# A change to a kernel

A Trainium2 kernel in raw Bass for eight cores. Each change is traced through the code before it is run; then its result is given, and at the end why.

## The inputs

From the reference program:

~~~python
D_MODEL = 1024
BATCH = 2
SEQ = 8192
DEPTH = 1
N_Q_HEADS = 8
N_KV_HEADS = 2
HEAD_DIM = 64
ATTN_WIDTH = N_Q_HEADS * HEAD_DIM
KV_WIDTH = N_KV_HEADS * HEAD_DIM
WINDOW = 128
BLOCK = 128
GMLP_GROUPS = 8
GMLP_GROUP_DIM = 64
GMLP_WIDTH = GMLP_GROUPS * GMLP_GROUP_DIM
CHUNK = 128
MIX_WIDTH = ATTN_WIDTH + GMLP_WIDTH
IN_WIDTH = ATTN_WIDTH + 2 * KV_WIDTH + 2 * GMLP_WIDTH
D_FF = 2816
FFN_RES = 0.5
EPS = 1e-6
def setup_inputs(seed: int = 0) -> dict:
    key = jax.random.key(seed)
    ks = jax.random.split(key, 24)
    f32 = jnp.float32
    L = DEPTH
    def nrm(k, shape, scale):
        return jax.random.normal(k, shape, f32) * scale
    def gain(k, n):
        return 1.0 + 0.02 * jax.random.normal(k, (L, n), f32)
    return {
        "x": jax.random.normal(ks[0], (BATCH, SEQ, D_MODEL), f32),
        "ffn1_norm_g": gain(ks[1], D_MODEL),
        "ffn1_w_gate": nrm(ks[2], (L, D_MODEL, D_FF), D_MODEL ** -0.5),
        "ffn1_w_up": nrm(ks[3], (L, D_MODEL, D_FF), D_MODEL ** -0.5),
        "ffn1_w_down": nrm(ks[4], (L, D_FF, D_MODEL), D_FF ** -0.5),
        "mix_norm_g": gain(ks[5], D_MODEL),
        "w_in": nrm(ks[6], (L, D_MODEL, IN_WIDTH), D_MODEL ** -0.5),
        "b_in": nrm(ks[7], (L, IN_WIDTH), 0.02),
        "attn_sinks": nrm(ks[8], (L, N_Q_HEADS), 1.0),
        "gmlp_ln_g": gain(ks[9], GMLP_WIDTH),
        "gmlp_ln_b": nrm(ks[10], (L, GMLP_WIDTH), 0.02),
        "gmlp_w_s": nrm(ks[11], (L, GMLP_GROUPS, CHUNK, CHUNK), CHUNK ** -0.5),
        "gmlp_b_s": 1.0 + nrm(ks[12], (L, GMLP_GROUPS, CHUNK), 0.02),
        "attn_out_norm_g": gain(ks[13], ATTN_WIDTH),
        "gmlp_out_norm_g": gain(ks[14], GMLP_WIDTH),
        "w_out": nrm(ks[15], (L, MIX_WIDTH, D_MODEL), MIX_WIDTH ** -0.5),
        "b_out": nrm(ks[16], (L, D_MODEL), 0.02),
        "ffn2_norm_g": gain(ks[17], D_MODEL),
        "ffn2_w_gate": nrm(ks[18], (L, D_MODEL, D_FF), D_MODEL ** -0.5),
        "ffn2_w_up": nrm(ks[19], (L, D_MODEL, D_FF), D_MODEL ** -0.5),
        "ffn2_w_down": nrm(ks[20], (L, D_FF, D_MODEL), D_FF ** -0.5),
        "final_norm_g": 1.0 + 0.02 * jax.random.normal(ks[21], (D_MODEL,), f32),
    }
~~~

## The kernel

This version passes the check below. Parts that the changes do not touch are left out, as marked.

~~~python
import contextlib
import numpy as np
import concourse.bass as bass
import concourse.mybir as mybir
from concourse.bass_utils import run_bass_kernel_spmd
F32 = mybir.dt.float32
BF16 = mybir.dt.bfloat16
U16 = mybir.dt.uint16
AF = mybir.ActivationFunctionType
ALU = mybir.AluOpType
AX = mybir.AxisListType
EPS = 1e-6
# ... lines 13 to 18 stand in the diff
PASS_TILES = [["a0", "a1", "a2"], [2, 3], [0, 1], [2, 3]]
PASS_COL = [0, 1152, 128, 1152]
class Queue:
    def __init__(self, h):
        self.h = h
        self.passed = {}
    def wait_ge(self, sem, val):
        if val > self.passed.get(sem.name, 0):
            self.passed[sem.name] = val
            self.h.wait_ge(sem, val)
def attention(slots, t, base):
    for i in range(4):
        n = 4 * t + i
        for half in range(2):
# ... lines 33 to 47 stand in the diff
    if p == 1:
        slots[0] += [("sq", ("nm", "h"), 0)]
        slots[1] += [("st", ("nm", "h"), 0), ("sq", ("nm", "h"), 1)]
        slots[2] += [("st", ("nm", "h"), 1)]
        base = 2
    slots[base] += [("sq", ("nm", t0), 0)]
    slots[base + 1] += [("st", ("nm", t0), 0), ("sq", ("nm", t0), 1)]
    slots[base + 2] += [("st", ("nm", t0), 1)] + ([("rs", ("nm", "h"))] if p == 1 else []) + [("rs", ("nm", t0))]
    if p == 1:
        slots[base + 3] += [("ap", ("nm", "h")), ("k", "h"), ("v", "h")]
    slots[base + 3] += [("ap", ("nm", t0), 0)]
    slots[base + 4] += [("ap", ("nm", t0), 1)]
# ... lines 60 to 68 stand in the diff
    slots[b + 3] += [("ap", ("nm", t1), 1)]
    projections(slots, t1, b + 4)
    attention(slots, t1, b + 7)
# ... lines 72 to 78 stand in the diff
        slots[c + 3] += [("ap", key, 0)]
        slots[c + 4] += [("ap", key, 1)]
    return slots
def whole_norm(key):
    n = len(NORM_PARTS(key))
    return ([[("sq", key, 0)]] + [[("st", key, i), ("sq", key, i + 1)] for i in range(n - 1)]
            + [[("st", key, n - 1), ("rs", key)], [("ap", key)]])
def NORM_PARTS(key):
    if key[0] == "y":
        return [range(0, 4), range(4, 8)]
    if key[0] == "n1" and key[1] in ("a0", "a1", "a2") or key[0] == "nf" and key[1] in ("3a", "3b"):
        return [range(r, r + 1) for r in range(8)]
    return [range(0, 4), range(4, 8)]
def ffn_groups(p, second):
    out = []
    for lf in range(11 * second, 11 * second + 11):
        out += [("up", p, lf, t) for t in PASS_TILES[p]]
# ... lines 96 to 101 stand in the diff
    out = []
    done = 0
    for i, g in enumerate(groups):
        upto = (i + 1) * len(slots) // len(groups)
        for s in slots[done:upto]:
            out += s
        done = upto
        out.append(g)
    return out
def flat(slots):
    return [step for s in slots for step in s]
def build_order():
# ... lines 114 to 121 stand in the diff
    order += woven(down_groups(0, 1), whole_norm(("n1", 2)) + whole_norm(("n1", 3)))
    for p, t0, t1 in ((1, 0, 1), (2, 2, 3)):
        groups = ffn_groups(p, 0) + down_groups(p, 0) + ffn_groups(p, 1) + down_groups(p, 1)
        for steps, group in zip(mixer_slots(p, t0, t1), groups, strict=True):
            order += steps + [group]
    order += woven(ffn_groups(3, 0) + down_groups(3, 0) + ffn_groups(3, 1),
                   whole_norm(("nf", 0)) + whole_norm(("nf", 1)))
    order += [("dn", 3, 1, dm, 2) for dm in range(8)]
    order += woven([("dn", 3, 1, dm, "3a") for dm in range(8)], whole_norm(("nf", 2)))
    tail = whole_norm(("nf", "3a"))
    order += woven([("dn", 3, 1, dm, "3b") for dm in range(8)], tail)
    order += flat(whole_norm(("nf", "3b")))
    return order
def build_program():
# ... lines 136 to 145 left out
    brow_d = dram("brow", [1, 512])
    bvrep_d = dram("bvrep", [128, 128])
    wsT_d = dram("wsT", [128, 8, 128])
    bsrep_d = dram("bsrep", [128, 4, 128])
    tri_d = dram("tri", [128, 3, 128])
# ... lines 151 to 154 left out
    def sb(name, shape, dt):
        return es.enter_context(nc.sbuf_tensor(name, shape, dt))
    x_sb = sb("x_sb", [128, 8, 2048], F32)
    h_sb = sb("h_sb", [128, 8, 1152], BF16)
    a_sb = sb("a_sb", [128, 11, 1152], BF16)
    wf_sb = sb("wf_sb", [128, NWF, 2816], BF16)
    wm_sb = sb("wm_sb", [128, NWM, 2048], BF16)
    hm_sb = sb("hm_sb", [128, 8, 512], BF16)
    q_sb = sb("q_sb", [128, 4, 512], BF16)
    u_sb = sb("u_sb", [128, 4, 512], BF16)
    gz_sb = sb("gz_sb", [128, 4, 512], BF16)
    yr_sb = sb("yr_sb", [128, 2, 8, 128], F32)
    p_sb = sb("p_sb", [128, 2, 8, 129], F32)
    pn_sb = sb("pn_sb", [128, 8, 128], BF16)
    pc_sb = sb("pc_sb", [128, 2, 8, 128], BF16)
    kT_sb = sb("kT_sb", [128, NT], BF16)
    v_sb = sb("v_sb", [128, 17, 128], BF16)
    sq_sb = sb("sq_sb", [128, 4, 512], BF16)
    rs_sb = sb("rs_sb", [128, 2, 512], F32)
    silu_sb = sb("silu_sb", [128, 2, 512], BF16)
    cvec_sb = sb("cvec_sb", [128, NCV], F32)
    ws_sb = sb("ws_sb", [128, 8, 128], BF16)
    bp_sb = sb("bp_sb", [128, 4, 128], F32)
    tri_sb = sb("tri_sb", [128, 3, 128], BF16)
    far_sb = sb("far_sb", [128, 128], F32)
    pick_sb = sb("pick_sb", [128, 128], U16)
    brow_sb = sb("brow_sb", [128, 512], BF16)
    bvrep_sb = sb("bvrep_sb", [128, 128], F32)
# ... lines 183 to 191 stand in the diff
    mv_sb = sb("mv_sb", [128, 4, 2], F32)
    lrs_sb = sb("lrs_sb", [128, 4], F32)
    psf = [es.enter_context(nc.psum_tensor(f"psf{i}", [128, 512], F32)) for i in range(4)]
    ps_s = es.enter_context(nc.psum_tensor("ps_s", [128, 2, 512], F32))
    psm = [ps_s[:, 0, :], ps_s[:, 1, :]]
# ... lines 197 to 203 stand in the diff
    p_gate, p_up, p_dn, p_st, p_bp = [semaphore(n) for n in ("p_gate", "p_up", "p_dn", "p_st", "p_bp")]
    p_k, p_v, p_q, p_u, p_z = [semaphore(n) for n in ("p_k", "p_v", "p_q", "p_u", "p_z")]
    p_s, p_t, p_pv, p_gm, p_wo = [semaphore(n) for n in ("p_s", "p_t", "p_pv", "p_gm", "p_wo")]
    a_sq, a_ln, a_rs, a_silu, a_k = [semaphore(n) for n in ("a_sq", "a_ln", "a_rs", "a_silu", "a_k")]
    a_q, a_z, a_u, a_lv = [semaphore(n) for n in ("a_q", "a_z", "a_u", "a_lv")]
# ... lines 209 to 222 stand in the diff
    NO, per_kind = {}, {}
    for step in ORDER:
        per_kind[step[0]] = per_kind.get(step[0], 0) + 1
        assert step not in NO, step
        NO[step] = per_kind[step[0]]
    PLACE = {step: i for i, step in enumerate(ORDER)}
    SQ_SLOT, SQ_AFTER = {}, {}
    ring, taken = 0, [0, 0, 0, 0]
    for step in ORDER:
        if step[0] == "sq":
            key, part = step[1], step[2]
            wide = key[0] != "y" and len(NORM_PARTS(key)) == 2
            if wide:
                ring = 0
            slots = [0, 1, 2, 3] if wide else [ring]
            SQ_SLOT[key, part] = slots[0]
            SQ_AFTER[key, part] = max(taken[s] for s in slots)
# ... lines 240 to 245 stand in the diff
            rows = AP_ROWS(step)
            if step[1][0] == "y":
# ... lines 248 to 255 stand in the diff
        e0, n = TILE[t]
        most = []
        for step in ORDER:
            if step[0] == "dn" and step[1] == p and step[2] == second:
                f0, m = TILE[step[4]]
                if f0 < e0 + n and e0 < f0 + m:
                    most.append((step[3], NO[step]))
        return [max(c for d, c in most if d == r) for r in range(8)]
    X_READY = {}
    for key in RS_KEYS:
        if key[0] == "nm":
            X_READY[key] = x_done(1 if key[1] in (2, 3) else 0, 1, key[1])
        elif key[0] == "n2":
# ... lines 269 to 271 left out
    def unit_of(step):
        if step[0] == "up":
            return ("wu", step[1], step[2])
        if step[0] == "dn":
            return ("wd", step[1], step[2], step[3] // 2)
        if step[0] in ("k", "v"):
# ... lines 278 to 280 left out
        if step[0] in ("u", "q"):
# ... lines 282 to 287 left out
    for step in ORDER:
        u = unit_of(step)
        if u:
            USERS.setdefault(u, []).append(step)
    DONE_BY = {"up": p_up, "dn": p_dn, "k": p_k, "v": p_v, "z": p_z, "u": p_u, "q": p_q, "wo": p_wo}
# ... lines 293 to 297 left out
    for u, users in USERS.items():
# ... lines 299 to 309 left out
        after = [held[pl] for pl in places if pl in held]
        LANDED[u] = []
        for pl in places:
            fills[pl] = fills.get(pl, 0) + 1
            LANDED[u].append((pl, 16 * fills[pl]))
            held[pl] = users[-1]
        LOADS.append((max([PLACE[s] for s in after], default=-1), PLACE[users[0]], u, after))
    LOADS.sort(key=lambda l: (l[0], l[1]))
    BANK = {}
    xTv = xT_d.rearrange("(c p) t -> p c t", p=128)
    def x_pieces(t):
        e0, n = TILE[t]
        if e0 >= 128:
            return [(0, n, x_sb[:, :, e0 - 128:e0 - 128 + n])]
        out = [(0, 128, xh)]
        if n > 128:
            out.append((128, n, x_sb[:, :, 0:n - 128]))
        return out
    def program_sp(sp):
        for i in range(4):
            sp.h.dma_start(out=x_sb[:, 2 * i:2 * i + 2, 0:256],
                           in_=xTv[:, 2 * i:2 * i + 2, 128:384]).then_inc(x_in[f"a0_{i}"], 16)
# ... lines 332 to 340 stand in the diff
        sp.h.dma_start(out=far_sb[:, :], in_=far_d).then_inc(c_far, 16)
        sp.h.dma_start(out=pick_sb[:, :], in_=pick_d).then_inc(c_pick, 16)
        sp.h.dma_start(out=bvrep_sb[:, :], in_=bvrep_d).then_inc(c_bv, 16)
        sp.h.dma_start(out=sink_sb[:, :, :], in_=sink_d).then_inc(c_sink, 16)
        for t in (2, 3):
            e0, n = TILE[t]
            sp.wait_ge(p_up, 18 + 12 * (t - 2))
            sp.h.dma_start(out=x_sb[:, :, e0 - 128:e0 - 128 + n], in_=xTv[:, :, e0:e0 + n]).then_inc(x_in[str(t)], 16)
        outs = 0
        for key in RS_KEYS:
            if key[0] == "nf":
                e0, n = TILE[key[1]]
# ... lines 353 to 362 stand in the diff
                return [wup_d[PASS_FFN[u[1]]][u[2]]]
            if u[0] == "wd":
                src = wdn_d[PASS_FFN[u[1]]][4 * u[2] + u[3]]
                if len(UNIT_SLOT[u]) == 2:
                    return [src[:, 0:2048], src[:, 2048:2816]]
                return [src]
# ... lines 369 to 377 left out
        def load(u):
            for (ring, s), src in zip(UNIT_SLOT[u], unit_pieces(u)):
                w = src.shape[-1]
                if ring == "f":
                    pool.h.dma_start(out=wf_sb[:, s, 0:w], in_=src).then_inc(wf_in[s], 16)
                else:
                    pool.h.dma_start(out=wm_sb[:, s, 0:w], in_=src).then_inc(wm_in[s], 16)
        def divided(step):
            n = step[1]
            pool.wait_ge(d_rd, n + 1)
            if n:
                pool.wait_ge(p_t, n)
            pool.h.tensor_tensor(pn_sb[:, :, :], p_sb[:, n % 2, :, 0:128],
# ... lines 391 to 396 stand in the diff
            i = RS_NO[key]
            y = yr_sb[:, n % 2, :, :]
            pool.wait_ge(c_cvec, 16)
            pool.wait_ge(a_rs, i + 1)
            pool.h.tensor_tensor(y, y, cvec_sb[:, GA:GA + 8].unsqueeze(2).to_broadcast([128, 8, 128]),
                                 ALU.mult).then_inc(g_yg, 1)
            pool.wait_ge(g_yg, n + 1)
            c0 = (n % 4) * 128
            pool.h.tensor_tensor(hm_sb[:, :, c0:c0 + 128].rearrange("p (a c) t -> p a c t", a=2),
                                 y.rearrange("p (a c) t -> p a c t", a=2),
                                 rs_sb[:, i % 2, 0:256].rearrange("p (a t) -> p a t", a=2).unsqueeze(2)
                                 .to_broadcast([128, 2, 4, 128]), ALU.mult).then_inc(g_ap, 1)
        do = {"N": divided, "ap": ap}
        firsts = [l for l in LOADS if l[0] < 0 and l[2][0] == "wu"]
# ... lines 411 to 425 stand in the diff
            while later and later[0][0] == i:
                _, _, u, after = later.pop(0)
# ... lines 428 to 433 stand in the diff
    def program_pe(pe):
        free = {}
        turn = {"f": 0, "m": 0}
        def take(bank, key):
            if bank in free:
# ... lines 439 to 449 left out
        def landed(u):
            for (ring, s), count in LANDED[u]:
                pe.wait_ge((wf_in if ring == "f" else wm_in)[s], count)
            return UNIT_SLOT[u][0][1]
        def up(step):
            _, p, lf, t = step
            e0, n = TILE[t]
            c0 = e0 - PASS_COL[p]
# ... lines 458 to 460 left out
            key = ("n1" if PASS_FFN[p] == 0 else "n2", t)
            bg, pg = next_f(("gate", g))
            for d in range(8):
                pe.wait_ge(*AP_DONE[key][d])
                m = pe.h.matmul(pg[:, 0:n], w[:, 0, d, :], h_sb[:, d, c0:c0 + n], start=d == 0, stop=d == 7)
            m.then_inc(p_gate, 1)
            bu, pu = next_f(("up", g))
            for d in range(8):
                m = pe.h.matmul(pu[:, 0:n], w[:, 1, d, :], h_sb[:, d, c0:c0 + n], start=d == 0, stop=d == 7)
            m.then_inc(p_up, 1)
            free[bg] = (a_silu, g)
            free[bu] = (d_a, g)
        def dn(step):
            _, p, second, dm, t = step
            e0, n = TILE[t]
            c0 = e0 - PASS_COL[p]
# ... lines 477 to 483 left out
            b, po = next_f(("dn", NO[step]))
            whole = t if t in PASS_TILES[p] else 3
            for l in range(11):
                pe.wait_ge(d_a, NO["up", p, 11 * second + l, whole])
                m = pe.h.matmul(po[:, 0:n], w[:, l, k * 128:(k + 1) * 128], a_sb[:, l, c0:c0 + n],
# ... lines 489 to 491 left out
        def st(step):
            _, key, part = step
            i = RS_NO[key]
            parts = NORM_PARTS(key)
            if part == 0:
                b, pq = next_m(("norm", i))
                open_norm[i] = b
            pq = BANK["norm", i]
# ... lines 500 to 506 stand in the diff
                last = True
# ... lines 508 to 514 stand in the diff
                last = part == len(parts) - 1
            m.then_inc(p_st, 1)
            if last:
                free[open_norm.pop(i)] = (a_ln, i + 1)
        open_norm = {}
        def bp(step):
            pe.wait_ge(d_con, 6)
            b, pr = next_m(("bp", 0))
            b2, pr2 = next_m(("bp", 1))
            for g in range(8):
                m = pe.h.matmul((pr, pr2)[g // 4][:, (g % 4) * 128:(g % 4 + 1) * 128], ones_sb[:, :], ws_sb[:, g, :],
                                start=True, stop=True)
            m.then_inc(p_bp, 1)
            free[b] = (d_bp, 8)
            free[b2] = (d_bp, 8)
        def normed(t):
            pe.wait_ge(*AP_DONE["nm", t][7])
        def k(step):
            t = step[1]
# ... lines 534 to 542 stand in the diff
        def v(step):
            t = step[1]
            n = TILE[t][1]
            s = landed(unit_of(step))
            w = wm_sb[:, s, 1024:2048].rearrange("p (c w) -> p c w", c=8)
            normed(t)
# ... lines 549 to 555 left out
        def z(step):
            _, t, pair = step
            landed(unit_of(step))
            pe.wait_ge(c_brow, 16)
            for i in range(2):
# ... lines 561 to 565 left out
                pe.h.matmul(pz[:, 0:512], ones_sb[:, :], brow_sb[:, :], start=False, stop=True).then_inc(p_z, 1)
                free[b] = (a_z, 4 * t + j + 1)
        def u(step):
            _, t, pair = step
# ... lines 570 to 577 left out
        def q(step):
            _, t, pair = step
# ... lines 580 to 587 left out
        def scores(step):
            _, n, half = step
            t, j = divmod(n, 4)
            take(4, ("s", n, half))
            take(5, ("s", n, half))
            pe.wait_ge(a_q, 2 * NO["q", t, half])
            pe.wait_ge(a_k, NO["k", t])
            for hh in range(2):
                for g in range(2):
                    gsl = slice(g * 64, (g + 1) * 64)
                    m = pe.h.matmul(ps_s[:, g, hh * 256:(hh + 1) * 256], q_sb[gsl, 2 * half + hh, j * 128:(j + 1) * 128],
                                    kT_sb[gsl, n * 128:(n + 2) * 128], start=True, stop=True)
            m.then_inc(p_s, 1)
            free[4] = (d_sc, NO[step])
            free[5] = (d_sc, NO[step])
        def turned(step):
# ... lines 604 to 606 left out
            pe.wait_ge(g_pn, n + 1)
            pe.wait_ge(c_tri, 16)
            for hd in range(8):
                half, g, r = hd // 4, hd // 2 % 2, hd % 2
                at = 4 * g + 2 * half + r
                m = pe.h.transpose(pt[:, at * 128:(at + 1) * 128], pn_sb[:, hd, :], tri_sb[:, 2, :])
# ... lines 613 to 626 left out
        def gm(step):
            n = step[1]
            b, pm = next_m(("gm", n))
            pm3 = pm.rearrange("p (c t) -> p c t", c=4)
            pe.wait_ge(d_vn, n + 1)
            for c in range(4):
                for gi in range(2):
                    g = 2 * c + gi
                    m = pe.h.matmul(pm3[gi * 64:(gi + 1) * 64, c, :], gz_sb[:, n % 4, g * 64:(g + 1) * 64], ws_sb[:, g, :],
# ... lines 636 to 638 left out
        def wo(step):
            _, t, dm = step
# ... lines 641 to 643 left out
            pe.wait_ge(*AP_DONE["y", 4 * t + 3][7])
# ... lines 645 to 648 left out
            free[b] = (d_wo, NO[step])
        do = {"up": up, "dn": dn, "st": st, "bp": bp, "k": k, "v": v, "z": z, "u": u, "q": q, "S": scores,
              "T": turned, "PV": weighted, "gm": gm, "wo": wo}
        pe.wait_ge(d_con, 2)
        for step in ORDER:
            if step[0] in do:
                do[step[0]](step)
# ... lines 656 to 661 stand in the diff
            if key[0] == "y":
                n = key[1]
                if part == 0:
                    act.wait_ge(a_y, n + 1)
                else:
                    act.wait_ge(d_yg, n + 1)
                src = yr_sb[:, n % 2, 4 * part:4 * part + 4, :].rearrange("p k t -> p (k t)")
                act.h.activation(sq_sb[:, s, :], src, AF.Square).then_inc(a_sq, 1)
                return
            r0, r1 = rows[0], rows[-1] + 1
            pieces = x_pieces(key[1])
            if key[0] == "n1" and key[1] == "a0":
                act.wait_ge(x_in[f"a0_{r0 // 2}"], 32)
            elif key[0] == "n1":
                act.wait_ge(x_in[str(key[1])], 16)
            elif key[0] == "n2":
                act.wait_ge(d_wo, X_READY[key][r1 - 1])
            else:
                act.wait_ge(d_dn, max(X_READY[key][r0:r1]))
            for c0, c1, src in pieces:
                if len(rows) == 1:
                    m = act.h.activation(sq_sb[:, s, c0:c1], src[:, r0, :], AF.Square)
                else:
                    m = act.h.activation(sq_sb[:, 0:4, c0:c1], src[:, r0:r1, :], AF.Square)
            m.then_inc(a_sq, 1)
        def rs(step):
            key = step[1]
            i = RS_NO[key]
            if key[0] == "y":
                n, scale = 256, 1.0 / 512
                act.wait_ge(p_st, NO["st", key, 0])
            else:
                n, scale = TILE[key[1]][1], 1.0 / 1024
                act.wait_ge(p_st, NO["st", key, len(NORM_PARTS(key)) - 1])
            if i >= 2:
                act.wait_ge(*AP_DONE[RS_KEYS[i - 2]][7])
            out = rs_sb[:, i % 2, 0:n]
            act.h.activation(out, BANK["norm", i][:, 0:n], AF.Ln, scale=scale, bias=eps_sb[:, 0:1]).then_inc(a_ln, 1)
            act.wait_ge(a_ln, i + 1)
            act.h.activation(out, out, AF.Exp, scale=-0.5).then_inc(a_rs, 1)
        def up(step):
# ... lines 703 to 708 left out
        def k(step):
            e0, n = TILE[step[1]]
            act.wait_ge(p_k, NO[step])
            act.wait_ge(c_cvec, 16)
            act.h.activation(kT_sb[:, e0:e0 + n], BANK["k", step[1]][:, 0:n], AF.Identity,
                             bias=cvec_sb[:, BA + 4:BA + 5]).then_inc(a_k, 1)
        def q(step):
            _, t, pair = step
            for i in range(2):
                c = 2 * pair + i
                act.wait_ge(p_q, 2 * (NO[step] - 1) + i + 1)
                act.h.activation(q_sb[:, c, :], BANK["q", t, c], AF.Identity,
                                 bias=cvec_sb[:, BA + c:BA + c + 1]).then_inc(a_q, 1)
        def z(step):
            _, t, pair = step
# ... lines 724 to 729 left out
        def u(step):
            _, t, pair = step
            if pair == 0 and t:
                act.wait_ge(d_yg, 4 * t)
            for i in range(2):
                c = 2 * pair + i
                act.wait_ge(p_u, 4 * t + c + 1)
                act.h.activation(u_sb[:, c, :], BANK["u", t, c], AF.Gelu_apprx_tanh,
                                 bias=cvec_sb[:, BA + 5 + c:BA + 6 + c]).then_inc(a_u, 1)
        def ln(step):
            i = NO[step]
            act.wait_ge(d_mv, 4 * i)
            if i > 1:
                act.wait_ge(d_vn, 4 * (i - 1))
            act.h.activation(lrs_sb[:, :], mv_sb[:, :, 1], AF.Ln, bias=eps_sb[:, 0:1]).then_inc(a_lv, 1)
            act.wait_ge(a_lv, i)
            act.h.activation(lrs_sb[:, :], lrs_sb[:, :], AF.Exp, scale=-0.5).then_inc(a_lrs, 1)
        def exps(step):
            n = step[1]
            act.wait_ge(d_sc, 2 * NO[step])
            p = p_sb[:, n % 2, :, :].rearrange("p h k -> p (h k)")
# ... lines 751 to 758 left out
        def weighted(step):
            n = step[1]
            act.wait_ge(p_pv, n + 1)
            act.wait_ge(*AP_DONE[("y", n - 2) if n >= 2 else ("nm", "h")][7])
            act.h.activation(yr_sb[:, n % 2, 0:4, :].rearrange("p k t -> p (k t)"), BANK["pv", n],
                             AF.Copy).then_inc(a_y, 1)
        do = {"sq": sq, "rs": rs, "up": up, "k": k, "q": q, "z": z, "u": u, "ln": ln, "X": exps, "T": turned,
              "PV": weighted}
        act.h.dma_start(out=cvec_sb[:, :], in_=cvec_d).then_inc(c_cvec, 16)
# ... lines 768 to 778 stand in the diff
                return
            i = RS_NO[key]
            dve.wait_ge(a_rs, i + 1)
            rs = rs_sb[:, i % 2, :]
# ... lines 783 to 803 stand in the diff
            e0, n = TILE[t]
            c0 = e0 - PASS_COL[p]
            dve.wait_ge(a_silu, g)
            dve.wait_ge(p_up, g)
            dve.h.tensor_tensor(a_sb[:, lf % 11, c0:c0 + n], silu_sb[:, g % 2, 0:n], BANK["up", g][:, 0:n],
                                ALU.mult).then_inc(d_a, 1)
        def dn(step):
            _, p, second, dm, t = step
            dve.wait_ge(p_dn, NO[step])
            po = BANK["dn", NO[step]]
            for c0, c1, src in x_pieces(t):
                x = src[:, dm, :]
                m = dve.h.scalar_tensor_tensor(x, po[:, c0:c1], 0.5, x, ALU.mult, ALU.add)
            m.then_inc(d_dn, 1)
        def bp(step):
            dve.wait_ge(p_bp, 1)
            dve.wait_ge(c_bp, 16)
            for g in range(8):
                c, gi = divmod(g, 2)
                sl = slice(gi * 64, (gi + 1) * 64)
                dve.h.scalar_tensor_tensor(bp_sb[sl, c, :], BANK["bp", g // 4][sl, (g % 4) * 128:(g % 4 + 1) * 128],
                                           cvec_sb[sl, LB + c:LB + c + 1], bp_sb[sl, c, :],
                                           ALU.mult, ALU.add).then_inc(d_bp, 1)
        def v(step):
            t = step[1]
            e0, n = TILE[t]
# ... lines 830 to 832 left out
            dve.h.tensor_tensor(v_sb[:, e0 // 128:e0 // 128 + m, :], BANK["v", t][:, 0:n].rearrange("p (j f) -> p j f", j=m),
                                bvrep_sb[:, :].unsqueeze(1).to_broadcast([128, m, 128]), ALU.add).then_inc(d_v, 1)
        def z(step):
            _, t, pair = step
            for i in range(2):
# ... lines 838 to 842 left out
                if t:
                    dve.wait_ge(a_lrs, NO["ln", t] - 1)
                dve.h.bn_aggr(mv_sb[:, j, :], lnst_sb[:, j, :]).then_inc(d_mv, 1)
        def ln(step):
            dve.wait_ge(a_lrs, NO[step])
            dve.wait_ge(d_mv, 4 * NO[step])
            for j in range(4):
                dve.h.tensor_scalar(gz_sb[:, j, :], gz_sb[:, j, :], mv_sb[:, j, 0:1], lrs_sb[:, j:j + 1],
                                    ALU.subtract, ALU.mult).then_inc(d_vn, 1)
        def shifted(step):
            _, n, half = step
            i = NO[step]
            dve.wait_ge(p_s, i)
            dve.wait_ge(c_pick, 16)
# ... lines 857 to 877 stand in the diff
            dve.h.tensor_reduce(den_sb[:, :], p_sb[:, n % 2, :, :], AX.X, ALU.add).then_inc(d_den, 1)
            dve.wait_ge(d_den, n + 1)
            if n:
                dve.wait_ge(g_pn, n)
            dve.h.reciprocal(rd_sb[:, :], den_sb[:, :]).then_inc(d_rd, 1)
        def masked(step):
            n = step[1]
            dve.wait_ge(a_pt, n + 1)
            for kb in range(2):
                dve.h.tensor_tensor(pc_sb[:, kb, :, :], pc_sb[:, 1, :, :],
                                    tri_sb[:, 1 - kb, :].unsqueeze(1).to_broadcast([128, 8, 128]),
                                    ALU.mult).then_inc(d_mk, 1)
        def gm(step):
            n = step[1]
            dve.wait_ge(p_gm, NO[step])
            pm3 = BANK["gm", n].rearrange("p (c t) -> p c t", c=4)
            y = yr_sb[:, n % 2, 4:8, :]
            dve.wait_ge(*AP_DONE[("y", n - 2) if n >= 2 else ("nm", "h")][7])
            for c in range(4):
                dve.h.scalar_tensor_tensor(y[:, c, :], pm3[:, c, :], cvec_sb[:, LG + c:LG + c + 1], bp_sb[:, c, :],
                                           ALU.mult, ALU.add).then_inc(d_g1, 1)
            dve.wait_ge(d_g1, 4 * NO[step])
            j = n % 4
            dve.h.tensor_tensor(y, y, u_sb[:, :, j * 128:(j + 1) * 128], ALU.mult).then_inc(d_yg, 1)
        def wo(step):
            _, t, dm = step
            e0, n = TILE[t]
            dve.wait_ge(p_wo, NO[step])
# ... lines 906 to 912 stand in the diff
        dve.h.memset(eps_sb[:, :], EPS).then_inc(d_con, 1)
        dve.wait_ge(c_cvec, 16)
        for step in ORDER:
            if step[0] == "bp":
                dve.wait_ge(c_ws, 16)
                dve.wait_ge(c_tri, 16)
                dve.wait_ge(c_sink, 16)
                for half in range(2):
# ... lines 921 to 927 stand in the diff
    NORM_PASS = {("n1", "a0"): 0, ("n1", "a1"): 0, ("n1", "a2"): 0, ("n1", 2): 1, ("n1", 3): 1,
                 ("n2", 0): 2, ("n2", 1): 2, ("n2", 2): 3, ("n2", 3): 3}
    with nc.Block() as block:
        @block.tensor
        def _(h):
            program_pe(Queue(h))
        @block.scalar
        def _(h):
            program_act(Queue(h))
        @block.vector
        def _(h):
            program_dve(Queue(h))
        @block.gpsimd
        def _(h):
            program_pool(Queue(h))
        @block.sync
        def _(h):
            program_sp(Queue(h))
    return nc
def make_in_maps(inp):
# ... lines 948 to 954 left out
    def up_units(gate, up):
        out = [np.concatenate([columns(gate[:, l * 128:(l + 1) * 128], 128),
                               columns(up[:, l * 128:(l + 1) * 128], 128)], axis=1) for l in range(22)]
# ... lines 958 to 973 left out
    pc = lambda v, n: np.ascontiguousarray(v.reshape(n, 128).T)
# ... lines 975 to 998 left out
    common["pick"] = np.ascontiguousarray(cur.T.astype(np.uint16))
    in_maps = []
    for c in range(8):
# ... lines 1002 to 1008 left out
        m["xT"] = np.ascontiguousarray(xs.T)
        far = np.zeros((128, 128), np.float32) if qd > 0 else np.where(prev.T > 0, np.float32(-1e30), np.float32(0))
        m["far"] = np.ascontiguousarray(far, dtype=np.float32)
        in_maps.append(m)
    return in_maps
def kernel(**inputs):
# ... lines 1015 to 1018 left out
    for c in range(8):
        b, qd = divmod(c, 4)
        out[b, qd * 2048:(qd + 1) * 2048, :] = np.asarray(res.results[c]["outT"], dtype=np.float32).T
    return out
~~~

## The check

Each version is built for the chip and then run in the instruction-level simulator with its race detector on. The run must end, and the outputs must be finite and agree with the reference within bounds. A version can fail by a data race, a semaphore race, a deadlock, NaN or inf, wrong values, a read of memory that it has not written, or a refusal by the build. The simulator fills memory that was never written with NaN and refuses most reads of bytes that still belong to an earlier tile. The race detector takes semaphore waits and drains, with what follows from them, as order. Queue order serves between TensorE's matmuls and transposes, except in the row-tile case below; on another engine it does not order a compute instruction's write after an earlier compute instruction's read, whatever the distance. It also counts as data races, when nothing orders them, two engines on one PSUM bank and 32-partition quadrant, reads included; two matmuls from different row tiles of one tiling mode into one bank and quadrant; and two Pool instructions in which different Q7 cores both read or both write the same 16 partitions, the cores being counted from each operand's start partition. A wait on an engine's compute instruction covers its earlier compute instructions. Most reads of SBUF or PSUM bytes last written under another tensor's name are refused, padding included.

## Change 1, to the kernel above

~~~diff
--- before.py
+++ after.py
@@ -13,6 +13,7 @@
 NT = 2176
 G1, GM, G2, GF, BA, BO, GA, GG, LG, LB, NCV = 0, 8, 16, 24, 32, 41, 49, 53, 57, 61, 65
 NWF, NWM = 3, 3
+FIRST_DVE = 4
 TILE = {"h": (0, 128), 0: (128, 512), 1: (640, 512), 2: (1152, 512), 3: (1664, 512),
         "a0": (0, 384), "a1": (384, 384), "a2": (768, 384), "3a": (1664, 256), "3b": (1920, 256)}
 PASS_FFN = [0, 0, 1, 1]
@@ -33,15 +34,15 @@
             slots[base + 4 * i + half][0:0] = [("S", n, half), ("C", n, half)]
     for i in range(4):
         n = 4 * t + i
-        for lag, step in ((3, ("X", n)), (4, ("N", n)), (6, ("T", n)), (7, ("M", n)), (8, ("gm", n)), (8, ("PV", n)),
-                          (9, ("sq", ("y", n), 0)), (9, ("sq", ("y", n), 1)), (10, ("st", ("y", n), 0)),
+        for lag, step in ((3, ("X", n)), (3, ("N", n)), (6, ("T", n)), (6, ("gm", n)), (7, ("M", n)), (8, ("PV", n)),
+                          (10, ("sq", ("y", n), 0)), (10, ("sq", ("y", n), 1)), (11, ("st", ("y", n), 0)),
                           (11, ("rs", ("y", n))), (12, ("ap", ("y", n)))):
             slots[base + 4 * i + lag].append(step)
 def projections(slots, t, base):
     for i, steps in enumerate(([("k", t), ("v", t)], [("q", t, 0)], [("q", t, 1)], [("u", t, 0)], [("z", t, 0)],
                                [("z", t, 1)], [("u", t, 1)])):
         slots[base + i] += steps
-    slots[base + 10].append(("ln", t))
+    slots[base + 6].append(("ln", t))
 def mixer_slots(p, t0, t1):
     slots = [[] for _ in range(76)]
     base = 0
@@ -60,9 +61,9 @@
     projections(slots, t0, base + 5)
     attention(slots, t0, base + 8)
     b = base + 8 + 25
-    slots[b - 3] += [("sq", ("nm", t1), 0)]
-    slots[b - 2] += [("st", ("nm", t1), 0), ("sq", ("nm", t1), 1)]
-    slots[b - 1] += [("st", ("nm", t1), 1), ("rs", ("nm", t1))]
+    slots[b - 2] += [("sq", ("nm", t1), 0)]
+    slots[b - 1] += [("st", ("nm", t1), 0), ("sq", ("nm", t1), 1)]
+    slots[b] += [("st", ("nm", t1), 1), ("rs", ("nm", t1))]
     slots[b] += [("wo", t0, dm) for dm in range(4)]
     slots[b + 1] += [("wo", t0, dm) for dm in range(4, 8)]
     slots[b + 2] += [("ap", ("nm", t1), 0)]
@@ -72,7 +73,7 @@
     e = b + 7 + 25
     slots[e] += [("wo", t1, dm) for dm in range(4)]
     slots[e + 1] += [("wo", t1, dm) for dm in range(4, 8)]
-    for key, c in ((("n2", t0), 60), (("n2", t1), e + 2)):
+    for key, c in ((("n2", t0), 62 if p == 1 else 60), (("n2", t1), e + 2)):
         slots[c] += [("sq", key, 0)]
         slots[c + 1] += [("st", key, 0), ("sq", key, 1)]
         slots[c + 2] += [("st", key, 1), ("rs", key)]
@@ -96,6 +97,8 @@
     return out
 def down_groups(p, second):
     return [("dn", p, second, dm, t) for dm in range(8) for t in PASS_TILES[p]]
+def SQ_BY_DVE(key, part):
+    return key[0] == "n1" and key[1] in ("a0", "a1", "a2") and part % 2 == 1
 def AP_ROWS(step):
     return range(8) if len(step) == 2 else range(4 * step[2], 4 * step[2] + 4)
 def woven(groups, slots):
@@ -114,8 +117,8 @@
     order = []
     first = ffn_groups(0, 0)
     by_tile = {t: [g for g in first if g[3] == t] for t in PASS_TILES[0]}
-    order += flat(whole_norm(("n1", "a0"))) + by_tile["a0"][:3]
-    order += flat(whole_norm(("n1", "a1"))) + by_tile["a1"][:1]
+    order += flat(whole_norm(("n1", "a0"))) + by_tile["a0"][:2]
+    order += flat(whole_norm(("n1", "a1"))) + by_tile["a0"][2:3] + by_tile["a1"][:1]
     order += flat(whole_norm(("n1", "a2"))) + by_tile["a1"][1:3] + by_tile["a2"][:3]
     order += first[9:]
     order += down_groups(0, 0) + [("bp",)] + ffn_groups(0, 1)
@@ -183,9 +186,7 @@
     ones_sb = sb("ones_sb", [128, 128], BF16)
     eps_sb = sb("eps_sb", [128, 1], F32)
     sink_sb = sb("sink_sb", [128, 2, 4], F32)
-    nsink_sb = sb("nsink_sb", [128, 2, 4], F32)
     nmx_sb = sb("nmx_sb", [128, 2, 4], F32)
-    nm_sb = sb("nm_sb", [128, 2, 4], F32)
     den_sb = sb("den_sb", [128, 8], F32)
     rd_sb = sb("rd_sb", [128, 8], F32)
     lnst_sb = sb("lnst_sb", [128, 4, 6], F32)
@@ -197,7 +198,7 @@
     psm += [es.enter_context(nc.psum_tensor(f"psm{i}", [128, 512], F32))[:, :] for i in (2, 3)]
     s4 = ps_s.rearrange("p g (h k) -> p (g h) k", h=2)
     xh = yr_sb.rearrange("p b k t -> p (b k t)")[:, 0:1024].rearrange("p (k t) -> p k t", k=8)
-    ost = yr_sb.rearrange("p b k t -> p (b k t)").rearrange("p (s t) -> p s t", s=4)
+    xg = p_sb.rearrange("p b h k -> p (b h k)")[:, 0:(8 - FIRST_DVE) * 384].rearrange("p (r t) -> p r t", t=384)
     wm2 = wm_sb[:, 0:2, :].rearrange("p s (c w) -> p s c w", c=8)
     def semaphore(name):
         return es.enter_context(nc.semaphore(name))
@@ -209,14 +210,14 @@
     a_lrs, a_ex, a_pt, a_y = [semaphore(n) for n in ("a_lrs", "a_ex", "a_pt", "a_y")]
     d_con, d_bp, d_ap, d_a, d_dn = [semaphore(n) for n in ("d_con", "d_bp", "d_ap", "d_a", "d_dn")]
     d_v, d_bns, d_mv = [semaphore(n) for n in ("d_v", "d_bns", "d_mv")]
-    d_vn, d_pick, d_mx, d_nm, d_sc = [semaphore(n) for n in ("d_vn", "d_pick", "d_mx", "d_nm", "d_sc")]
+    d_vn, d_pick, d_mx, d_sc = [semaphore(n) for n in ("d_vn", "d_pick", "d_mx", "d_sc")]
     d_den, d_rd, d_mk, d_g1 = [semaphore(n) for n in ("d_den", "d_rd", "d_mk", "d_g1")]
-    d_yg, d_wo, d_far = [semaphore(n) for n in ("d_yg", "d_wo", "d_far")]
-    g_pn, g_yg, g_ap = [semaphore(n) for n in ("g_pn", "g_yg", "g_ap")]
+    d_yg, d_wo, d_far, d_sq, d_sk = [semaphore(n) for n in ("d_yg", "d_wo", "d_far", "d_sq", "d_sk")]
+    g_pn, g_yg, g_ap, g_xg, g_h = [semaphore(n) for n in ("g_pn", "g_yg", "g_ap", "g_xg", "g_h")]
     wf_in = [semaphore(f"wf_in{i}") for i in range(NWF)]
     wm_in = [semaphore(f"wm_in{i}") for i in range(NWM)]
     x_in = {k: semaphore(f"x_in_{k}") for k in ("a0_0", "a0_1", "a0_2", "a0_3", "a1", "a2", "2", "3")}
-    o_out = [semaphore(f"o_out{i}") for i in range(4)]
+    o_out = semaphore("o_out")
     c_cvec, c_bp, c_ws, c_tri, c_far, c_pick, c_brow, c_bv, c_sink = [
         semaphore(n) for n in ("c_cvec", "c_bp", "c_ws", "c_tri", "c_far", "c_pick", "c_brow", "c_bv", "c_sink")]
     ORDER = build_order()
@@ -240,6 +241,12 @@
             for s in slots:
                 taken[s] = NO["st", key, part] if key[0] != "y" else NO["st", key, 0]
             ring = (slots[-1] + 1) % 4
+    SQ_DONE, sq_n = {}, {a_sq: 0, d_sq: 0}
+    for step in ORDER:
+        if step[0] == "sq":
+            sem = d_sq if SQ_BY_DVE(step[1], step[2]) else a_sq
+            sq_n[sem] += 1
+            SQ_DONE[step[1], step[2]] = (sem, sq_n[sem])
     AP_DONE, rows_d, rows_g = {}, 0, 0
     for step in ORDER:
         if step[0] == "ap":
@@ -248,8 +255,12 @@
                 rows_g += 1
                 AP_DONE[step[1]] = 8 * [(g_ap, rows_g)]
             else:
+                if step[1] == ("n1", "a0"):
+                    rows = rows[:FIRST_DVE]
                 AP_DONE.setdefault(step[1], []).extend((d_ap, rows_d + i + 1) for i in range(len(rows)))
                 rows_d += len(rows)
+                if step[1] == ("n1", "a0"):
+                    AP_DONE[step[1]] += [(g_h, i + 1) for i in range(8 - FIRST_DVE)]
     RS_KEYS = [step[1] for step in ORDER if step[0] == "rs"]
     RS_NO = {key: i for i, key in enumerate(RS_KEYS)}
     def x_done(p, second, t):
@@ -332,9 +343,9 @@
         for t in ("a1", "a2"):
             e0, n = TILE[t]
             if t == "a1":
-                sp.wait_ge(wf_in[1], 16)
+                sp.wait_ge(x_in["a0_3"], 32)
             else:
-                sp.wait_ge(x_in["a1"], 16)
+                sp.wait_ge(wf_in[2], 16)
             sp.h.dma_start(out=x_sb[:, :, e0 - 128:e0 - 128 + n], in_=xTv[:, :, e0:e0 + n]).then_inc(x_in[t], 16)
         sp.wait_ge(p_up, 9)
         sp.h.dma_start(out=bp_sb[:, :, :], in_=bsrep_d).then_inc(c_bp, 16)
@@ -353,10 +364,9 @@
                 for d in range(8):
                     sp.wait_ge(*AP_DONE[key][d])
                     sp.h.dma_start(out=outT_d[d * 128:(d + 1) * 128, e0 - 128:e0 - 128 + n],
-                                   in_=ost[:, outs % 4, 0:n]).then_inc(o_out[outs % 4], 16)
+                                   in_=x_sb[:, d, e0 - 128:e0 - 128 + n]).then_inc(o_out, 16)
                     outs += 1
-        for i in range(4):
-            sp.wait_ge(o_out[i], 16 * (outs // 4))
+        sp.wait_ge(o_out, 16 * outs)
     def program_pool(pool):
         def unit_pieces(u):
             if u[0] == "wu":
@@ -391,6 +401,10 @@
                                  rd_sb[:, :].unsqueeze(2).to_broadcast([128, 8, 128]), ALU.mult).then_inc(g_pn, 1)
         def ap(step):
             key = step[1]
+            if key == ("n1", "a0"):
+                pool.wait_ge(a_rs, 1)
+                for r in range(FIRST_DVE, 8):
+                    pool.h.tensor_tensor(h_sb[:, r, 0:384], xg[:, r - FIRST_DVE, :], rs_sb[:, 0, 0:384], ALU.mult).then_inc(g_h, 1)
             if key[0] != "y":
                 return
             n = key[1]
@@ -411,15 +425,20 @@
         early = [l for l in LOADS if l[0] < 0 and l[2][0] != "wu"]
         later = [l for l in LOADS if l[0] >= 0]
         for i, (_, _, u, _) in enumerate(firsts):
-            if i:
+            if i == 1:
+                pool.wait_ge(x_in["a0_0"], 32)
+            if i == 2:
+                pool.wait_ge(x_in["a0_3"], 32)
+            load(u)
+            if i == 1:
+                pool.wait_ge(c_cvec, 16)
                 pool.wait_ge(x_in["a0_2"], 32)
-            load(u)
-        pool.wait_ge(c_cvec, 16)
-        pool.wait_ge(d_con, 1)
-        pool.wait_ge(p_up, 9)
-        pool.h.dma_start(out=brow_sb[0:1, :], in_=brow_d).then_inc(c_brow, 16)
-        pool.h.dma_start(out=tri_sb[:, :, :], in_=tri_d).then_inc(c_tri, 16)
-        pool.h.dma_start(out=ws_sb[:, :, :], in_=wsT_d).then_inc(c_ws, 16)
+                pool.wait_ge(x_in["a0_3"], 32)
+                for c0, c1, src in x_pieces("a0"):
+                    pool.h.tensor_tensor(xg[:, :, c0:c1], src[:, FIRST_DVE:8, :],
+                                         cvec_sb[:, G1 + FIRST_DVE:G1 + 8].unsqueeze(2).to_broadcast([128, 8 - FIRST_DVE, c1 - c0]),
+                                         ALU.mult).then_inc(g_xg, 1)
+        pool.wait_ge(g_xg, 2)
         for i, step in enumerate(ORDER):
             if step[0] in do:
                 do[step[0]](step)
@@ -428,6 +447,12 @@
                 for s in after:
                     pool.wait_ge(DONE_BY[s[0]], PER_STEP.get(s[0], 1) * NO[s])
                 load(u)
+            if step == ("up", 0, 7, "a0"):
+                pool.wait_ge(p_up, NO[step])
+                pool.wait_ge(d_con, 1)
+                pool.h.dma_start(out=brow_sb[0:1, :], in_=brow_d).then_inc(c_brow, 16)
+                pool.h.dma_start(out=tri_sb[:, :, :], in_=tri_d).then_inc(c_tri, 16)
+                pool.h.dma_start(out=ws_sb[:, :, :], in_=wsT_d).then_inc(c_ws, 16)
             if step == ("dn", 0, 0, 0, "a0"):
                 for _, _, u, _ in early:
                     load(u)
@@ -500,7 +525,7 @@
             if key[0] == "y":
                 for half in range(2):
                     s = SQ_SLOT[key, half]
-                    pe.wait_ge(a_sq, NO["sq", key, half])
+                    pe.wait_ge(*SQ_DONE[key, half])
                     for r in range(4):
                         m = pe.h.matmul(pq[:, half * 128:half * 128 + 128], ones_sb[:, :],
                                         sq_sb[:, s, r * 128:(r + 1) * 128], start=r == 0, stop=r == 3)
@@ -508,7 +533,7 @@
             else:
                 n = TILE[key[1]][1]
                 s = SQ_SLOT[key, part]
-                pe.wait_ge(a_sq, NO["sq", key, part])
+                pe.wait_ge(*SQ_DONE[key, part])
                 for r in parts[part]:
                     m = pe.h.matmul(pq[:, 0:n], ones_sb[:, :], sq_sb[:, s + r - parts[part][0], 0:n],
                                     start=r == 0, stop=r == 7)
@@ -534,9 +559,9 @@
             n = TILE[t][1]
             s = landed(unit_of(step))
             w = wm_sb[:, s, 0:1024].rearrange("p (c w) -> p c w", c=8)
-            normed(t)
             b, pk = next_m(("k", t))
             for d in range(8):
+                pe.wait_ge(*AP_DONE["nm", t][d])
                 m = pe.h.matmul(pk[:, 0:n], w[:, d, :], hm_sb[:, d, 0:n], start=d == 0, stop=d == 7)
             m.then_inc(p_k, 1)
             free[b] = (a_k, NO[step])
@@ -656,6 +681,8 @@
     def program_act(act):
         def sq(step):
             _, key, part = step
+            if SQ_BY_DVE(key, part):
+                return
             rows = NORM_PARTS(key)[part]
             s = SQ_SLOT[key, part]
             act.wait_ge(p_st, SQ_AFTER[key, part])
@@ -768,11 +795,11 @@
         for i in range(4):
             act.h.dma_start(out=xh[:, 2 * i:2 * i + 2, :], in_=xTv[:, 2 * i:2 * i + 2, 0:128]).then_inc(x_in[f"a0_{i}"], 16)
         act.wait_ge(d_con, 3)
+        act.h.activation(lrs_sb[:, 0:1], eps_sb[:, :], AF.Square)
         for step in ORDER:
             if step[0] in do:
                 do[step[0]](step)
     def program_dve(dve):
-        outs = [0]
         def ap(step):
             key = step[1]
             if key[0] == "y":
@@ -783,21 +810,27 @@
             kind, t = key
             e0, n = TILE[t]
             gcol = {"n1": G1, "nm": GM, "n2": G2, "nf": GF}[kind]
-            for r in AP_ROWS(step):
+            for r in range(FIRST_DVE) if key == ("n1", "a0") else AP_ROWS(step):
                 for c0, c1, src in x_pieces(t):
                     if kind == "nm":
                         dest = hm_sb[:, r, c0:c1]
                     elif kind == "nf":
-                        if outs[0] >= 4:
-                            dve.wait_ge(o_out[outs[0] % 4], 16 * (outs[0] // 4))
-                        dest = ost[:, outs[0] % 4, c0:c1]
-                        outs[0] += 1
+                        dest = src[:, r, :]
                     else:
                         col = e0 - PASS_COL[NORM_PASS[key]]
                         dest = h_sb[:, r, col + c0:col + c1]
                     m = dve.h.scalar_tensor_tensor(dest, src[:, r, :], cvec_sb[:, gcol + r:gcol + r + 1], rs[:, c0:c1],
                                                    ALU.mult, ALU.mult)
                 m.then_inc(d_ap, 1)
+        def sq(step):
+            _, key, part = step
+            if not SQ_BY_DVE(key, part):
+                return
+            dve.wait_ge(x_in[f"a0_{part // 2}" if key[1] == "a0" else key[1]], 32 if key[1] == "a0" else 16)
+            dve.wait_ge(p_st, SQ_AFTER[key, part])
+            for c0, c1, src in x_pieces(key[1]):
+                m = dve.h.tensor_tensor(sq_sb[:, SQ_SLOT[key, part], c0:c1], src[:, part, :], src[:, part, :], ALU.mult)
+            m.then_inc(d_sq, 1)
         def up(step):
             _, p, lf, t = step
             g = NO[step]
@@ -857,21 +890,19 @@
             dve.h.copy_predicated(s4[:, :, 0:128], pick_sb[:, :].unsqueeze(1).to_broadcast([128, 4, 128]),
                                   s4[:, :, 128:256]).then_inc(d_pick, 1)
             dve.wait_ge(d_pick, i)
+            dve.h.tensor_copy(s4[:, :, 128], sink_sb[:, half, :]).then_inc(d_sk, 1)
             if n == 0:
                 dve.wait_ge(c_far, 16)
                 dve.h.tensor_tensor(s4[:, :, 0:128], s4[:, :, 0:128],
                                     far_sb[:, :].unsqueeze(1).to_broadcast([128, 4, 128]), ALU.add).then_inc(d_far, 1)
                 dve.wait_ge(d_far, half + 1)
-            dve.h.tensor_reduce(nmx_sb[:, half, :], s4[:, :, 0:128], AX.X, ALU.max, negate=True).then_inc(d_mx, 1)
+            dve.wait_ge(d_sk, i)
+            dve.h.tensor_reduce(nmx_sb[:, half, :], s4[:, :, 0:129], AX.X, ALU.max, negate=True).then_inc(d_mx, 1)
             dve.wait_ge(d_mx, i)
-            dve.h.tensor_tensor(nm_sb[:, half, :], nmx_sb[:, half, :], nsink_sb[:, half, :], ALU.min).then_inc(d_nm, 1)
-            dve.wait_ge(d_nm, i)
             if n >= 2:
                 dve.wait_ge(g_pn, n - 1)
-            p = p_sb[:, n % 2, 4 * half:4 * half + 4, :]
-            dve.h.tensor_tensor(p[:, :, 128], nm_sb[:, half, :], nsink_sb[:, half, :], ALU.subtract)
-            dve.h.tensor_tensor(p[:, :, 0:128], s4[:, :, 0:128],
-                                nm_sb[:, half, :].unsqueeze(2).to_broadcast([128, 4, 128]), ALU.add).then_inc(d_sc, 1)
+            dve.h.tensor_tensor(p_sb[:, n % 2, 4 * half:4 * half + 4, :], s4[:, :, 0:129],
+                                nmx_sb[:, half, :].unsqueeze(2).to_broadcast([128, 4, 129]), ALU.add).then_inc(d_sc, 1)
         def summed(step):
             n = step[1]
             dve.wait_ge(a_ex, n + 1)
@@ -906,7 +937,7 @@
             x = x_sb[:, dm, e0 - 128:e0 - 128 + n]
             dve.h.scalar_tensor_tensor(x, BANK["wo", t, dm], cvec_sb[:, BO + dm:BO + dm + 1], x,
                                        ALU.add, ALU.add).then_inc(d_wo, 1)
-        do = {"ap": ap, "up": up, "dn": dn, "bp": bp, "v": v, "z": z, "ln": ln, "C": shifted, "N": summed,
+        do = {"sq": sq, "ap": ap, "up": up, "dn": dn, "bp": bp, "v": v, "z": z, "ln": ln, "C": shifted, "N": summed,
               "M": masked, "gm": gm, "wo": wo}
         dve.h.memset(brow_sb[:, :], 0.0).then_inc(d_con, 1)
         dve.h.memset(ones_sb[:, :], 1.0).then_inc(d_con, 1)
@@ -921,7 +952,7 @@
                     w = ws_sb[:, 4 * half:4 * half + 4, :]
                     dve.h.tensor_tensor(w, w, tri_sb[:, 0, :].unsqueeze(1).to_broadcast([128, 4, 128]),
                                         ALU.mult).then_inc(d_con, 1)
-                dve.h.tensor_scalar(nsink_sb[:, :, :], sink_sb[:, :, :], -8.0, None, ALU.mult,
+                dve.h.tensor_scalar(sink_sb[:, :, :], sink_sb[:, :, :], 8.0, None, ALU.mult,
                                     ALU.bypass).then_inc(d_con, 1)
             if step[0] in do:
                 do[step[0]](step)
~~~

### Trace

1. The diff, in order.
- `FIRST_DVE = 4` is added.
- Attention lags: N 4→3, gm 8→6, sq 9→10, st 10→11. `ln` moves from slot +10 to +6. The t1 `nm` norm moves one slot later. `n2` of t0 starts at 62 for p=1.
- `SQ_BY_DVE` gives the odd parts of a0, a1, a2 to VectorE, with `SQ_DONE` and `d_sq`. The opening order takes two a0 groups, then the third after a1's norm.
- `nsink_sb`, `nm_sb` and `ost` go. `xg` is a view of `p_sb`. `d_sk`, `g_xg`, `g_h` are new, and `o_out` becomes one semaphore.
- `AP_DONE` of a0 is four `d_ap` and four `g_h` entries. SP's waits for a1 and a2 change, and outputs leave from `x_sb`.
- Pool makes `xg` and rows 4–7 of h, and issues the brow, tri and ws loads later. `k` waits row by row.
- ACT gets a dummy Square. VectorE gets `sq`, an in-place `nf`, and a sink column in PSUM.

2. `xg` shapes. (8-4)*384 = 1536 floats against 2*8*129 = 2064 in `p_sb`. `x_pieces("a0")` gives `(0,128,xh)` and `(128,384,x_sb[:, :, 0:256])`, so the operands are [128,4,128] and [128,4,256]. All are SBUF, legal for Pool, and start at partition 0. Pool has waited on `c_cvec` 16 and on `a0_2` and `a0_3` at 32, which are SP's 16 plus ACT's 16 and cover rows 4–7. `pool.wait_ge(g_xg, 2)` stands before the read, which matters because the Trainium skill (GPSIMD engine) says consecutive Pool instructions are no barrier between cores.

3. Can VectorE's first write of `p_sb` (n=0, 1, with no `g_pn` wait) meet Pool's read of `xg`? PE's a0 `up` waits `g_h` 1..4 on rows 4–7, and `p_s` comes later from PE. `dve.wait_ge(p_s, i)` therefore carries the order. `dn` rewriting `xh` is ordered in the same way by `p_dn`.

4. `AP_DONE[a0][7]` is now `(g_h, 4)`. ACT's rs for a2 has i=2 and rewrites `rs_sb[:, 0]` after waiting on that, which says nothing of VectorE's reads. The same step waits `p_st` of a2's last part. PE issued that after its a0 `up`, which waited `d_ap` 1..4. VectorE's reads are covered.

5. Split squares. Part i takes slot i%4. VectorE part 5 takes slot 1 and waits `SQ_AFTER` = 2; a1 again starts at slot 0. PE waits on `SQ_DONE` before each st, so a later ACT write to a slot, behind `p_st`, also follows VectorE's write. ACT returns without an increment on VectorE's parts, and `sq_n` counts the two semaphores separately. VectorE's later `dn` write over x follows its own square read by `d_sq` → PE → `p_dn`.

6. Opening order: a0 2, a0 1, a1 1, a1 2, a2 3 make nine, and `first[9:]` follows. ("up",0,7,"a0") is then number 9+12+1 = 22. Pool waits `p_up` 22 there; the lf7 weights were queued when lf4 ended, so no cycle forms. `d_con` 1 precedes the brow load, and bp waits `c_tri` and `c_ws` later.

7. SP's wait on `wf_in[2]` 16: could a second fill meet it? The refill of slot 2 needs lf2's a2 group, which needs x of a2, which SP issues after this wait. The first fill alone can meet it.

8. gm moved to lag 6. Its VectorE part reads `u_sb` with no `a_u` wait. With `ln` now at +6, is u pair 1 still covered? `slots[base + i] += steps` places u pair 1 in slot +6 first, and `ln` is appended behind it. VectorE waits `a_lrs` from ACT, which covers ACT's earlier u. First gm: slot base+14, after `ln` at base+11. Overwriting `yr_sb`: gm(n) at 4i+6 waits ap(n-2), at 4i+4.

9. N at lag 3 follows X in the same slot. Pool waits `p_t` n, and T(n-1) stands at 4i+2. `den_sb`'s rewrite is behind `a_ex`, which follows `d_sc` of n, issued after the earlier reciprocal.

10. Norm collisions. p=1: t1 attention starts at 42, its last PV is slot 62, `n2` st at 63 and 64, and y3's sq at 64, st and rs at 65. y3's sq waits for `n2`'s st part 1, which is behind it in slot 64. Does that lock ACT and PE? The st needs only `n2` sq part 1, issued in slot 63; PE does not depend on y3's sq before it. p=2 is the same two slots earlier. RS order y2, n2, y3 makes y3 wait ap(y2) at 62, already issued.

11. `n2` writes h where pass 1 was read. Ups end at group index 59, and the last st at 64 (62 for p=2) comes later on PE, so `a_rs` covers those reads. For t1 `nm`, the ap at b+2 overwrites `hm_sb` that wo reads at b and b+1; there st precedes wo, so `a_rs` alone is not enough. VectorE's own wo steps wait `p_wo` for all eight first, which supplies the order.

12. Sink arithmetic. `sink_sb` becomes 8·sink; its write (`d_con` 6) reaches VectorE through PE's bp and `p_bp`. `copy_predicated` reads columns 128:256, and `d_pick` is waited before column 128 is overwritten. The copy is [128,4] fp32 into PSUM, a legal width. `d_sk` precedes the reduction over 129 columns, so the value is -max(scores, 8·sink), as the old minimum was; adding it gives 8·sink-max in column 128, as before. The far add touches only 0:128.

13. `nmx_sb` used to be protected by `d_nm`, now removed. It is rewritten two steps later. PE's `take(4)` makes S wait the preceding `d_sc`, and VectorE waits `p_s`; `d_sc` is on the instruction reading `nmx_sb`. Closed.

14. Output: VectorE normalises x in place, after ACT's square through `a_rs`. The DMA waits `AP_DONE`, and no later step writes those columns; 3a and 3b are disjoint. Five keys of eight rows give 40 DMAs and one final wait for 640. The Trainium skill (DMA) warns about partial counts on a shared semaphore; this wait needs every increment.

15. ACT's dummy reads `eps_sb` after `d_con` 3. Its write of `lrs_sb` is followed much later by `ln`, behind `d_mv`, which depends on ACT's z results. `k` waits each row it reads, and v keeps `normed`. The bodies of `next_m` and ACT's z are left out; nothing printed makes them fail.

16. Weighing: no fault was met. The riskiest new access is Pool's use of `p_sb` as `xg`, closed by `pe.wait_ge(*AP_DONE[key][d])` on `g_h`; next is u's cover through `a_lrs`, closed by the append order. The forecast is a pass.

Verdict before the run: it passes the check (chance of passing: 84 in 100).

### Result

The version passed the check. It also gave the right result on a Trainium2 chip.

## Why change 1 passed

A near version deadlocked:

~~~text
DeadlockException: Deadlock detected!
simulate(): machine quiescent with 5 timeline(s) still parked — deadlock:
  Core 0: PE waits for ACT, ACT waits for PE.
  Core 0: PE is stuck at I-2624 (EventSemaphore, just before kernel.py:660): a_ln (Sem116) is 7 and must be >= 8. ACT I-8045 (Activation, kernel.py:726) would add 1, but comes 4 instructions after I-8041, where ACT is stuck; 27 more instructions would add to it.
  Core 0: ACT is stuck at I-8041 (EventSemaphore, just before kernel.py:735): p_gate (Sem100) is 86 and must be >= 87. PE I-2643 (Matmult, kernel.py:490) would add 1, but comes 19 instructions after I-2624, where PE is stuck; 111 more instructions would add to it.
[cut]
~~~

From that version to this one:

~~~diff
--- before.py
+++ after.py
@@ -36,5 +36,5 @@
         n = 4 * t + i
         for lag, step in ((3, ("X", n)), (3, ("N", n)), (6, ("T", n)), (6, ("gm", n)), (7, ("M", n)), (8, ("PV", n)),
-                          (9, ("sq", ("y", n), 0)), (9, ("sq", ("y", n), 1)), (10, ("st", ("y", n), 0)),
+                          (10, ("sq", ("y", n), 0)), (10, ("sq", ("y", n), 1)), (11, ("st", ("y", n), 0)),
                           (11, ("rs", ("y", n))), (12, ("ap", ("y", n)))):
             slots[base + 4 * i + lag].append(step)
@@ -62,7 +62,7 @@
     attention(slots, t0, base + 8)
     b = base + 8 + 25
-    slots[b - 3] += [("sq", ("nm", t1), 0)]
-    slots[b - 2] += [("st", ("nm", t1), 0), ("sq", ("nm", t1), 1)]
-    slots[b - 1] += [("st", ("nm", t1), 1), ("rs", ("nm", t1))]
+    slots[b - 2] += [("sq", ("nm", t1), 0)]
+    slots[b - 1] += [("st", ("nm", t1), 0), ("sq", ("nm", t1), 1)]
+    slots[b] += [("st", ("nm", t1), 1), ("rs", ("nm", t1))]
     slots[b] += [("wo", t0, dm) for dm in range(4)]
     slots[b + 1] += [("wo", t0, dm) for dm in range(4, 8)]
@@ -74,5 +74,5 @@
     slots[e] += [("wo", t1, dm) for dm in range(4)]
     slots[e + 1] += [("wo", t1, dm) for dm in range(4, 8)]
-    for key, c in ((("n2", t0), 60), (("n2", t1), e + 2)):
+    for key, c in ((("n2", t0), 62 if p == 1 else 60), (("n2", t1), e + 2)):
         slots[c] += [("sq", key, 0)]
         slots[c + 1] += [("st", key, 0), ("sq", key, 1)]
~~~

The tightest place is the PSUM bank that `st` opens for a `y` norm and that only `rs` frees, through `free[open_norm.pop(i)] = (a_ln, i + 1)`.

In the near version `st` of y0 stood at lag 10 and `rs` at lag 11. For p=1 the first attention starts at slot 10, so `st` fell in slot 20 and `rs` in slot 21. The moved `(6, ("gm", n))` puts gm of n=1 into slot 20 as well, behind that `st`.

The message fits exactly. y0 is norm i=7 (a0, a1, a2, n1 2, n1 3, nm h, nm 0 come first), so its bank is freed at `a_ln` 8, where PE is stuck just before gm's matmul. ACT is stuck on `p_gate` 87: pass 0 has 66 ups, and slot 20's group is the 21st of pass 1. PE issues that gate after gm, while ACT issues the Ln after that group. That closes the cycle.

Here `(11, ("rs", ("y", n)))` follows `st` at lag 11 directly. No PE step or group stands between them in ORDER, so ACT can reach Ln with nothing from PE later than `st`. The rule, that waits must not close a circle through program order, comes from the code and the message. Which banks `next_m` hands out is not printed; that gm met y0's bank is what the message shows.

The trace in hindsight. The forecast was right, but no step tested what the near version's run shows: how long a norm's PSUM bank is held between `st` and `rs`. Step 8 followed the moved gm only through `u_sb` and `yr_sb`. Step 10 asked about a lock between ACT and PE, but over squares.

Step 10 is false in its labels: "y3's sq at 64" is y7, since the attention starting at 42 has n = 4 to 7, and "RS order y2, n2, y3" is y6, n2, y7. Its slot numbers hold.

Step 2 gives a reason that does not fit: the writes and reads of `xg` all start at partition 0, so each Q7 core reads only what it wrote itself. The wait on `g_xg` is still needed, because between two compute instructions of one engine the check takes queue order as order only on TensorE.

Step 15 rested on the left-out `next_m`. The result settles that doubt for this order of steps.

To carry over. When steps move in a hand-written order, check for each PSUM bank that no later taker of that same bank on PE stands, together with a group that the freeing engine must serve first, between the step that opens the bank and the step that frees it.
